# A change to a kernel

A Trainium2 kernel in raw Bass for eight cores. Each change is traced through the code before it is run; then its result is given, and at the end why.

## The inputs

From the reference program:

~~~python
D_MODEL = 1024
BATCH = 8
SEQ = 2048
DEPTH = 1
N_HEADS_A = 4
HEAD_QK = 64
HEAD_V = 2 * HEAD_QK
ATTN_WIDTH = N_HEADS_A * HEAD_V
Q_BLOCK = 128
CONV_WIDTH = 512
CONV_KERNEL = 31
Q_COLS = N_HEADS_A * 2 * HEAD_QK
K_COLS = N_HEADS_A * 2 * HEAD_QK
V_COLS = ATTN_WIDTH
GLU_COLS = 2 * CONV_WIDTH
GATE_COLS = 2 * D_MODEL
IN_COLS = Q_COLS + K_COLS + V_COLS + GLU_COLS + GATE_COLS
D_FF = ((8 * D_MODEL + 3 * 256 - 1) // (3 * 256)) * 256
N_BUCKETS = 32
MAX_EXACT = 16
MAX_DISTANCE = 128
EPS = 1e-6
NEG_INF = -1e30
def setup_inputs(seed: int = 0) -> dict:
    key = jax.random.key(seed)
    ks = jax.random.split(key, 24)
    f = jnp.float32
    nrm = lambda k, shape, s: jax.random.normal(k, shape, f) * s
    L, D = DEPTH, D_MODEL
    return {
        'x': nrm(ks[0], (BATCH, SEQ, D), 1.0),
        'c': nrm(ks[1], (BATCH, D), 1.0),
        'w_ada': nrm(ks[2], (L, D, 6 * D), D ** -0.5),
        'b_ada': nrm(ks[3], (L, 6 * D), 0.02),
        'norm1_g': 1.0 + nrm(ks[4], (L, D), 0.02),
        'norm2_g': 1.0 + nrm(ks[5], (L, D), 0.02),
        'final_g': 1.0 + nrm(ks[6], (D,), 0.02),
        'w_in': nrm(ks[7], (L, D, IN_COLS), D ** -0.5),
        'lambda_q1': nrm(ks[8], (L, HEAD_QK), 0.1),
        'lambda_k1': nrm(ks[9], (L, HEAD_QK), 0.1),
        'lambda_q2': nrm(ks[10], (L, HEAD_QK), 0.1),
        'lambda_k2': nrm(ks[11], (L, HEAD_QK), 0.1),
        'rel_bias': nrm(ks[12], (N_BUCKETS, N_HEADS_A), 0.5),
        'attn_sub_g': 1.0 + nrm(ks[13], (L, HEAD_V), 0.02),
        'w_o_attn': nrm(ks[14], (L, ATTN_WIDTH, D), ATTN_WIDTH ** -0.5),
        'conv_w': nrm(ks[15], (L, CONV_KERNEL, CONV_WIDTH), CONV_KERNEL ** -0.5),
        'conv_b': nrm(ks[16], (L, CONV_WIDTH), 0.02),
        'conv_ln_g': 1.0 + nrm(ks[17], (L, CONV_WIDTH), 0.02),
        'conv_ln_b': nrm(ks[18], (L, CONV_WIDTH), 0.02),
        'w_o_conv': nrm(ks[19], (L, CONV_WIDTH, D), CONV_WIDTH ** -0.5),
        'b_o_conv': nrm(ks[20], (L, D), 0.02),
        'w_out': nrm(ks[21], (L, D, D), D ** -0.5),
        'w_ffn_in': nrm(ks[22], (L, D, 2 * D_FF), D ** -0.5),
        'w_ffn_out': nrm(ks[23], (L, D_FF, D), D_FF ** -0.5),
    }
~~~

## The kernel

This version passes the check below. Parts that the changes do not touch are left out, as marked.

~~~python
import math
from contextlib import ExitStack
import numpy as np
import concourse.bass as bass
import concourse.mybir as mybir
from concourse.bass_utils import run_bass_kernel_spmd
F32 = mybir.dt.float32
BF16 = mybir.dt.bfloat16
U8 = mybir.dt.uint8
AF = mybir.ActivationFunctionType
ALU = mybir.AluOpType
AX = mybir.AxisListType
S = 2048
D = 1024
NT = 16
# ... lines 16 to 19 left out
EPS = 1e-6
ARENA = 207 * 1024
KB = 1024
# ... lines 23 to 25 left out
        self.sem = sem
# ... lines 27 to 30 left out
    def up(self, *point, by=1):
        self.n += by
        self.points[point] = self.n
        return by
    def at(self, *point):
        if self.known is None:
            return 1
        return self.known[self.name][point]
# ... lines 39 to 41 left out
        self.met = {}
    def wait_ge(self, sig, value):
        if self.met.get(sig.name, 0) < value:
            self.e.wait_ge(sig.sem, value)
            self.met[sig.name] = value
class Banks:
    def __init__(self, place):
        self.out = {}
        self.place = place
# ... lines 51 to 53 left out
    def ring(self, *group):
        b = self.first + self.n % self.of
# ... lines 56 to 61 stand in the diff
        return before
def _esize(dt):
    return mybir.dt.size(dt)
K_BADA, K_N1, K_N2, K_BOC, K_G, K_B31, K_CB, K_LG, K_LB = 128, 176, 184, 192, 200, 201, 205, 221, 237
K_MASK, K_BLK, K_ALL = 253, 285, 413
# ... lines 67 to 87 left out
NS = len(STEPS)
CHUNK_END = {g: h * 8 + c for g, (h, c, p) in enumerate(STEPS) if p == c}
def fill_table():
    glu = lambda h: [('G', h, m, w) for m in range(4) for w in (3, 2)]
    qk = lambda h: [('Q', h, w, c) for w in range(2) for c in range(4)]
    conv = lambda h: [('C', h, gl) for gl in range(4)]
    units = (glu(0) + qk(1) + conv(0) + glu(1) + qk(2) + glu(2) + qk(3) + conv(1) + glu(3) + conv(2) + conv(3))
    assert 2 * len(units) == NS
# ... lines 96 to 104 stand in the diff
    def din(name, shape):
# ... lines 106 to 108 left out
    wada_d = din("w_adaT", [48, 128, D])
# ... lines 110 to 121 left out
    win3 = win_d.rearrange("(kc p) n -> p kc n", p=128)
# ... lines 123 to 127 left out
    out4 = out_d.rearrange("(t r m) d -> t m r d", m=4, r=32)
    sigs, place = {}, {}
    with ExitStack() as es:
        mem = es.enter_context(nc.sbuf_tensor("mem", [128, ARENA], U8))
        ps = es.enter_context(nc.psum_tensor("ps", [128, 4096], F32))
        def sig(name):
            sigs[name] = Sig(es.enter_context(nc.semaphore(name)), name, known)
            return sigs[name]
        d_cols, d_c, d_lam, d_fg, d_bias = sig("d_cols"), sig("d_c"), sig("d_lam"), sig("d_fg"), sig("d_bias")
# ... lines 137 to 146 stand in the diff
        d_fw = [sig("d_fw%d" % i) for i in range(2)]
        d_wo = [sig("d_wo%d" % i) for i in range(2)]
        d_out = [sig("d_out%d" % i) for i in range(2)]
        po_set, po_rs, po_step = sig("po_set"), sig("po_rs"), sig("po_step")
        po_xs, po_wb, po_pw, po_cs = sig("po_xs"), sig("po_wb"), sig("po_pw"), sig("po_cs")
        pe_gt, pe_tr, pe_v = sig("pe_gt"), sig("pe_tr"), sig("pe_v")
        pe_q, pe_glu, pe_s, pe_av = sig("pe_q"), sig("pe_glu"), sig("pe_s"), sig("pe_av")
        pe_conv, pe_an, pe_ln = sig("pe_conv"), sig("pe_an"), sig("pe_ln")
# ... lines 155 to 167 stand in the diff
        def at_bank(*group):
            return place[group] if known is None else known["place"][group]
        def V(off, dt, *shape, parts=128):
            n = 1
            for s_ in shape:
                n *= s_
            ap = mem[0:parts, off:off + n * _esize(dt)].bitcast(dt)
            if len(shape) == 2:
                ap = ap.rearrange("p (a b) -> p a b", b=shape[1])
            elif len(shape) == 3:
                ap = ap.rearrange("p (a b c) -> p a b c", b=shape[1], c=shape[2])
            return ap
        def bank(b):
            return ps[:, b * 512:(b + 1) * 512]
# ... lines 182 to 189 left out
        c_cols = V(alloc(K_ALL * 4), F32, K_ALL)
        ident_f = c_cols[:, 0:128]
        bada = c_cols[:, K_BADA:K_BADA + 48]
        n1g, n2g = c_cols[:, K_N1:K_N1 + 8], c_cols[:, K_N2:K_N2 + 8]
# ... lines 194 to 196 left out
        blk = c_cols[:, K_BLK:K_BLK + 128]
        taps = V(alloc(16 * 36 * 4), F32, 16, 36)
# ... lines 199 to 202 left out
        ada = V(alloc(48 * 4), F32, 48)
        A1 = V(alloc(32), F32, 8)
        A2 = V(alloc(32), F32, 8)
# ... lines 206 to 210 left out
        EB = V(alloc(4 * 256 * 2), BF16, 4, 256)
# ... lines 212 to 221 stand in the diff
        tvC, rsC = [V(alloc(64), F32, 16) for _ in range(2)]
        epi = [[V(alloc(32), F32, 2) for _ in range(6)] for _ in range(3)]
# ... lines 224 to 231 left out
        o_UG = alloc(2 * 4160)
        o_WB = alloc(4 * 2304)
        o_WIN = alloc(16 * KB)
        o_TMP = alloc(20 * KB)
# ... lines 236 to 254 left out
        US = [V(o_US + i * 4096, BF16, 4, 512) for i in range(2)]
        USt = [u.rearrange("p m (t n) -> p t m n", t=4) for u in US]
        UG = [V(o_UG + i * 4160, BF16, 4, 520) for i in range(2)]
        WB = [V(o_WB + i * 2304, BF16, 36, 32) for i in range(4)]
        WIN = [V(o_WIN + i * 8192, BF16, 8, 512) for i in range(2)]
        oS = [V(o_TMP + i * 2080, F32, 4, 129) for i in range(3)]
        ant = [V(o_TMP + 6240 + i * 512, BF16, 2, 128) for i in range(3)]
        gluT = [V(o_TMP + 8 * KB + i * 2048, F32, 512) for i in range(2)]
        csq = V(o_TMP + 12 * KB, F32, 512)
        junk_2 = V(o_TMP + 14 * KB, BF16, 1024)
        cs1 = V(o_TMP + 16 * KB, F32, 512)
        cs2 = V(o_TMP + 18 * KB, F32, 512)
        YT = V(o_V, BF16, 8, S)
        assert o_V + 32 * KB <= o_PT
        WG = [V(o_WIN + i * 2048, BF16, 8, 128) for i in range(4)]
        WOA = V(o_WIN + 8 * KB, BF16, 4, D)
# ... lines 271 to 277 stand in the diff
        ln_th = [V(o_TMP + i * KB, F32, 512) for i in (12, 16)]
        ln_zp = THF
# ... lines 280 to 285 stand in the diff
        FW = [V(o_UG, BF16, 8, 512), V(o_WB, BF16, 8, 512)]
# ... lines 287 to 293 left out
        OUTS = [V(o_AN + 12 * KB, F32, 1024), V(o_F + 6144, F32, 1024)]
# ... lines 295 to 297 left out
            return [st * 128, 512 + st * 128, 1536 + st * 128, 2048 + st * 128]
# ... lines 299 to 306 stand in the diff
            q = Waits(e)
            banks = Banks(place)
            def claim(b, s_, *point):
                before = banks.take(b, s_, *point)
                if before is not None:
                    q.wait_ge(before[0], before[0].at(*before[1]))
# ... lines 313 to 340 left out
            def unit_part(unit, half):
# ... lines 342 to 372 left out
                else:
                    gl = unit[2]
                    w = WB[(4 * st + gl) % 4].rearrange("p (q m) c -> p q (m c)", m=4)
                    for s_ in (range(5) if half == 0 else range(5, 9)):
                        I = e.matmul(bank(b), lhsT=w[:, s_, :], rhs=UG[st % 2][:, gl, s_:s_ + 512],
                                     start=(s_ == 0), stop=(s_ == 8))
                    if half:
                        I.then_inc(pe_conv.sem, pe_conv.up(4 * st + gl))
# ... lines 381 to 387 stand in the diff
                I.then_inc(pe_an.sem, pe_an.up(k))
# ... lines 389 to 440 left out
            late_tails = [TAIL[g] for g in range(NS + SK, NSLOT) if g in TAIL]
# ... lines 442 to 448 stand in the diff
                    I = e.matmul(bank(ba), lhsT=WG[f % 4][:, kc, :], rhs=HT[:, kc, m * 512:(m + 1) * 512],
# ... lines 450 to 508 stand in the diff
                                 start=(c == 0), stop=(c == 3))
                I.then_inc(pe_gate.sem, pe_gate.up('c', f, m))
# ... lines 511 to 534 left out
            for hf in range(2):
                q.wait_ge(ac_ht, ac_ht.at(2, hf * 4 + 3))
                q.wait_ge(dv_ht, dv_ht.at(2, hf * 4 + 3))
                for g in range(11):
# ... lines 539 to 541 left out
                    for fi in range(2):
                        f = 2 * g + fi
                        for tcx in range(2):
# ... lines 545 to 548 left out
                            for kc in range(8):
                                I = e.matmul(bank(ba), lhsT=w[:, kc, fi * 128:(fi + 1) * 128], rhs=H2T[:, kc, sl],
                                             start=(kc == 0), stop=(kc == 7))
                            I.then_inc(pe_ff1.sem, pe_ff1.up(hf, f, tcx, 0))
                            for kc in range(8):
# ... lines 554 to 559 stand in the diff
                for nq in range(4):
                    k = hf * 4 + nq
                    q.wait_ge(d_wo[k % 2], d_wo[k % 2].at(k))
                    for t in range(8):
                        b = banks.ring('ff2', hf, nq, t)
                        claim(b, dv_x2, 'w', hf, nq, t)
                        for f in range(NF):
                            I = e.matmul(bank(b)[:, 0:256], lhsT=ACTT[f][:, t * 128:(t + 1) * 128],
# ... lines 568 to 575 left out
        def _(e):
# ... lines 577 to 602 left out
            for h in range(NH):
                e.activation(out=EB[:, h, :], in_=bias_t[:, h, :], func=AF.Exp,
                             bias=negb31[:, h:h + 1], scale=1.0).then_inc(ac_eb.sem, ac_eb.up(h))
            q.wait_ge(dv_set, dv_set.at('lams'))
            e.activation(out=lams[:, 2:4], in_=lams[:, 0:2], func=AF.Exp).then_inc(ac_lam.sem, ac_lam.up())
            for g in range(NSLOT):
                if g - 3 in CHUNK_END:
# ... lines 610 to 617 stand in the diff
                    if unit[0] == 'G' and unit[3] == 3:
                        _, st, m, _w = unit
                        q.wait_ge(pe_glu, pe_glu.at(st, m, 3))
                        if st or m >= 2:
                            q.wait_ge(dv_u, dv_u.at(*((st, m - 2) if m >= 2 else (st - 1, m + 2))))
                        e.activation(out=gluT[m % 2], in_=bank(at_bank(*unit)), func=AF.Tanh,
                                     scale=0.5).then_inc(ac_glu.sem, ac_glu.up(st, m))
                if g < NS:
# ... lines 626 to 630 left out
                    e.activation(out=PT[g % 4][:, :, 0:n], in_=two_banks(g)[:, :, 0:n], func=AF.Exp,
                                 scale=0.125).then_inc(ac_p.sem, ac_p.up(g))
                if g - 4 in CHUNK_END:
                    k = CHUNK_END[g - 4]
# ... lines 635 to 642 stand in the diff
                    q.wait_ge(dv_u2, dv_u2.at(g - 2))
                e.activation(out=ln_th[g % 2], in_=ln_xn[g % 2], func=AF.Tanh, bias=lnhalf[:, 16 + g:17 + g],
                             scale=lnhalf[:, g:g + 1])
                e.activation(out=ln_zp[g % 2], in_=ln_xn[g % 2], func=AF.Identity, bias=lnhalf[:, 16 + g:17 + g],
                             scale=lnhalf[:, g:g + 1]).then_inc(ac_ln.sem, ac_ln.up(g))
            for it in range(32):
                f, m = GA[it]
                q.wait_ge(pe_gate, pe_gate.at('ga', f, m))
                if it >= 3:
# ... lines 652 to 658 stand in the diff
                    e.activation(out=ln_rstd, in_=ln_rstd, func=AF.Exp,
                                 scale=-0.5).then_inc(ac_var.sem, ac_var.up('rstd'))
                if LN_AT.get(it - 1, 16) < 16:
                    ln_act(LN_AT[it - 1])
            for it in range(32):
                f, m = GA[it]
                q.wait_ge(pe_gate, pe_gate.at('gc', f, m))
# ... lines 666 to 671 left out
                             scale=0.5).then_inc(ac_gate.sem, ac_gate.up('gc', f, m))
# ... lines 673 to 733 left out
        def _(e):
            q = Waits(e)
            def step(I):
                I.then_inc(dv_step.sem, dv_step.up())
            q.wait_ge(d_cols, d_cols.at())
            e.tensor_copy(out=ident_b, in_=ident_f).then_inc(dv_set.sem, dv_set.up('ident'))
            e.tensor_scalar(out=negb31, in0=c_cols[:, K_B31:K_B31 + 4], scalar1=-1.0, scalar2=None,
# ... lines 741 to 747 stand in the diff
                                   op1=ALU.mult).then_inc(dv_c.sem, dv_c.up())
# ... lines 749 to 770 left out
            def ada_col(i, src, junk):
                q.wait_ge(dv_ada, dv_ada.n)
                e.scalar_tensor_tensor(out=junk, in0=src, scalar=0.5, in1=cbc, op0=ALU.mult,
                                       op1=ALU.mult, accum_out=ada[:, i:i + 1]).then_inc(dv_ada.sem, dv_ada.up(i))
# ... lines 775 to 820 left out
            def near(g):
# ... lines 822 to 826 left out
                if p == c:
                    e.tensor_tensor(out=pt[:, :, 0:256], in0=pt[:, :, 0:256], in1=ebn, op=ALU.mult)
                    e.tensor_tensor(out=pt[:, :, 256:384], in0=pt[:, :, 256:384], in1=ebn[:, :, 0:128],
                                    op=ALU.mult).then_inc(dv_p.sem, dv_p.up(g))
                else:
                    e.tensor_tensor(out=pt[:, :, 256:384], in0=pt[:, :, 256:384], in1=ebn[:, :, 128:256],
# ... lines 833 to 845 stand in the diff
                                            op1=ALU.mult))
                q.wait_ge(dv_step, dv_step.n)
                for s_ in range(2):
# ... lines 849 to 862 stand in the diff
                e.tensor_copy(out=ANv[:, h, c * 256:(c + 1) * 256], in_=bank_bf(at_bank('an', k))[:, 0:256]).then_inc(
                    dv_an.sem, dv_an.up(k))
# ... lines 865 to 872 left out
            for g in range(NSLOT):
# ... lines 874 to 882 left out
                if 0 <= g - 1 < NS and STEPS[g - 1][2] >= STEPS[g - 1][1] - 1:
                    near(g - 1)
                if g - 3 in CHUNK_END:
# ... lines 886 to 909 stand in the diff
                q.wait_ge(ac_var, ac_var.at('rstd'))
                if g < 16:
# ... lines 912 to 915 left out
                    q.wait_ge(dv_step, dv_step.n)
                    e.tensor_tensor(out=xn, in0=xn, in1=ln_rstd, op=ALU.mult).then_inc(dv_ln.sem, dv_ln.up('xn', g))
                if g >= 2:
# ... lines 919 to 941 stand in the diff
                    I = e.tensor_scalar(out=gdiag[kc], in0=ident_f, scalar1=ada[:, c0 + kc:c0 + kc + 1],
                                        scalar2=None, op0=ALU.mult)
                I.then_inc(dv_gt.sem, dv_gt.up('dg', i))
            def gt_ev(i):
                dst, scl = (gt1bc, 0.5) if i < 3 else (gt2bc, 1.0)
                q.wait_ge(pe_gt, pe_gt.at(i))
                e.tensor_scalar(out=dst[:, (i - 1) % 2 * 512:((i - 1) % 2 + 1) * 512], in0=bank(at_bank('gt', i)),
                                scalar1=scl, scalar2=None, op0=ALU.mult).then_inc(dv_gt.sem, dv_gt.up('bc', i))
            for it in range(32):
                f, m = GA[it]
                q.wait_ge(ac_gate, ac_gate.at('ga', f, m))
                q.wait_ge(pe_gate, pe_gate.at('a', f, m))
# ... lines 954 to 962 stand in the diff
                if it in LN_AT:
                    ln_dve(LN_AT[it])
            for it in range(32):
# ... lines 966 to 968 left out
                step(e.scalar_tensor_tensor(out=tg_ring[it % 2], in0=tg_ring[it % 2], scalar=1.0, in1=cvb_ring[it % 2],
                                            op0=ALU.add, op1=ALU.mult))
# ... lines 971 to 976 stand in the diff
                k = hf * 8 + t
                pr = k // 2
                q.wait_ge(pe_tr, pe_tr.at(2, k))
                q.wait_ge(dv_set, dv_set.at('A2'))
                if hf:
                    q.wait_ge(pe_ff1, pe_ff1.at(0, NF - 1, 1, 1))
                pb = bank_bf(at_bank('tr2', pr, 1)).rearrange("p (a b) -> p a b", b=256)
                c0 = (t - 1) * 128
                for kc in range(4, 8):
# ... lines 986 to 992 stand in the diff
                    sl = slice(n * 512, (n + 1) * 512)
# ... lines 994 to 1010 left out
            for hf in range(2):
                for f in range(NF):
                    for tcx in range(2):
# ... lines 1014 to 1022 left out
                            q.wait_ge(pe_ff2, pe_ff2.at(0, 3, 7))
                        e.scalar_tensor_tensor(out=ACTT[f][:, sl], in0=th, scalar=0.5,
# ... lines 1025 to 1030 stand in the diff
                    for t in range(8):
                        tg_ = hf * 8 + t
# ... lines 1033 to 1052 left out
        def _(e):
# ... lines 1054 to 1093 left out
            def load_stage_w(st):
# ... lines 1095 to 1098 left out
                    q.wait_ge(pe_glu, pe_glu.at(st - 2, 3, 2))
                    q.wait_ge(pe_q, pe_q.at(st - 2, 1, 3))
# ... lines 1101 to 1109 stand in the diff
                norm1(t)
# ... lines 1111 to 1113 left out
            for i in range(2):
                I = e.memset(UG[i][:, :, 0:8], 0.0)
            I.then_inc(po_set.sem, po_set.up('UG'))
            load_stage_w(1)
            def taps_w(g):
# ... lines 1119 to 1121 left out
                else:
                    q.wait_ge(ac_eb, ac_eb.at(3))
                    q.wait_ge(ac_ss, ac_ss.at(1, 15))
                    q.wait_ge(dv_ada, dv_ada.at(15))
                e.tensor_tensor(out=WB[g % 4], in0=taps[:, g, :].unsqueeze(2).broadcast_to([128, 36, 32]),
                                in1=mask.unsqueeze(1).broadcast_to([128, 36, 32]),
# ... lines 1128 to 1136 stand in the diff
                    po_pw.sem, po_pw.up(k))
# ... lines 1138 to 1147 left out
                                op=ALU.mult).then_inc(po_cs.sem, po_cs.up('sq', g))
# ... lines 1149 to 1181 left out
            def load_fw(k):
# ... lines 1183 to 1186 left out
                    q.wait_ge(pe_ff1, pe_ff1.at(k0 // 11, 2 * (k0 % 11) + 1, 1, 1))
# ... lines 1188 to 1195 stand in the diff
                    d_fw[s_].sem, d_fw[s_].up(k, by=16))
# ... lines 1197 to 1236 left out
        def _(e):
# ... lines 1238 to 1252 left out
            e.dma_start(out=bias_t, in_=bias_d.rearrange("p (h q) -> p h q", q=256)).then_inc(
                d_bias.sem, d_bias.up(by=16))
            e.dma_start(out=lamr, in_=bass.AP(lam_d.tensor, 0, [[0, 128], [1, 256]])).then_inc(
                d_lam.sem, d_lam.up(by=16))
# ... lines 1257 to 1303 stand in the diff
_NC_CACHE = {}
# ... lines 1305 to 1308 left out
def kernel(x, c, w_ada, b_ada, norm1_g, norm2_g, final_g, w_in,
# ... lines 1310 to 1316 left out
        _NC_CACHE['nc'] = build_nc()
# ... lines 1318 to 1324 stand in the diff
    cols = np.concatenate([np.eye(128, dtype=np.float32), col(b_ada), col(norm1_g), col(norm2_g), col(b_o_conv),
                           col(attn_sub_g), np.broadcast_to(f(rel_bias)[31:32], (128, 4)), ccol(conv_b),
                           ccol(conv_ln_g), ccol(conv_ln_b), one32, blk], axis=1)
    table = np.concatenate([f(rel_bias), np.full((1, 4), -30000.0, np.float32)])
# ... lines 1329 to 1335 stand in the diff
        "lam4": np.ascontiguousarray(lam4), "bias": np.ascontiguousarray(bias), "w_o_attn": f(w_o_attn)[0],
# ... lines 1337 to 1346 left out
~~~

## The check

Each version is built for the chip and then run in the instruction-level simulator with its race detector on. The run must end, and the outputs must be finite and agree with the reference within bounds. A version can fail by a data race, a semaphore race, a deadlock, NaN or inf, wrong values, a read of memory that it has not written, or a refusal by the build. The simulator fills memory that was never written with NaN and refuses most reads of bytes that still belong to an earlier tile. The race detector takes semaphore waits and drains, with what follows from them, as order. Queue order serves between TensorE's matmuls and transposes, except in the row-tile case below; on another engine it does not order a compute instruction's write after an earlier compute instruction's read, whatever the distance. It also counts as data races, when nothing orders them, two engines on one PSUM bank and 32-partition quadrant, reads included; two matmuls from different row tiles of one tiling mode into one bank and quadrant; and two Pool instructions in which different Q7 cores both read or both write the same 16 partitions, the cores being counted from each operand's start partition. A wait on an engine's compute instruction covers its earlier compute instructions. Most reads of SBUF or PSUM bytes last written under another tensor's name are refused, padding included.

## Change 1, to the kernel above

~~~diff
--- before.py
+++ after.py
@@ -56,6 +56,9 @@
         self.n += 1
         self.place[group] = b
         return b
+    def put(self, b, *group):
+        self.place[group] = b
+        return b
     def take(self, b, sig, *point):
         before = self.out.get(b)
         self.out[b] = (sig, point)
@@ -96,9 +99,11 @@
     at = {g: [(units[g // 2], g % 2)] for g in range(NS)}
     return at, {2 * i + 1: [u] for i, u in enumerate(units)}
 FILL, DONE = fill_table()
-TAIL = {g + 9: k for g, k in CHUNK_END.items()}
-NSLOT = NS + 14
-ADA2 = {36 * (i // 8) + 12 + 3 * (i % 8): 16 + i for i in range(32)}
+TAIL = {g + 11: k for g, k in CHUNK_END.items()}
+NSLOT = NS + 16
+ADA2 = {36 * (i // 2) + 18 + 12 * (i % 2): 16 + i for i in range(8)}
+ADA_C = {2 * i: 24 + i for i in range(16)}
+ADA_F = {2 + 2 * i: 40 + i for i in range(8)}
 WB_AT = {g: i for i, g in enumerate((6, 12, 18, 24, 44, 52, 60, 68, 114, 117, 120, 123, 131, 133, 135, 137))}
 def program(known):
     nc = bass.Bass("TRN2", target_bir_lowering=False)
@@ -137,10 +142,10 @@
         d_taps = sig("d_taps")
         d_x = [sig("d_x%d" % i) for i in range(8)]
         d_wa = [sig("d_wa%d" % i) for i in range(8)]
-        d_wb = [sig("d_wb%d" % i) for i in range(3)]
+        d_wb = [sig("d_wb%d" % i) for i in range(2)]
         d_win = [sig("d_win%d" % i) for i in range(2)]
         d_ug = [sig("d_ug%d" % i) for i in range(2)]
-        d_u2 = [sig("d_u2%d" % i) for i in range(8)]
+        d_u2 = [sig("d_u2%d" % i) for i in range(4)]
         d_wg = [sig("d_wg%d" % i) for i in range(4)]
         d_woa, d_woc, d_wout = sig("d_woa"), sig("d_woc"), sig("d_wout")
         d_x1 = [sig("d_xr%d" % i) for i in range(16)]
@@ -155,13 +160,12 @@
         pe_gate, pe_wout, pe_ff1, pe_ff2 = sig("pe_gate"), sig("pe_wout"), sig("pe_ff1"), sig("pe_ff2")
         ac_c, ac_ss, ac_ht = sig("ac_c"), sig("ac_ss"), sig("ac_ht")
         ac_lam, ac_eb, ac_glu, ac_p, ac_o = sig("ac_lam"), sig("ac_eb"), sig("ac_glu"), sig("ac_p"), sig("ac_o")
-        ac_sq = sig("ac_sq")
+        ac_sq, ac_ant = sig("ac_sq"), sig("ac_ant")
         ac_ln, ac_var, ac_gate, ac_ff = sig("ac_ln"), sig("ac_var"), sig("ac_gate"), sig("ac_ff")
         dv_step = sig("dv_step")
         dv_c, dv_ada, dv_gt, dv_set, dv_v, dv_ht, dv_xs = (sig("dv_c"), sig("dv_ada"), sig("dv_gt"), sig("dv_set"),
                                                           sig("dv_v"), sig("dv_ht"), sig("dv_xs"))
-        dv_q, dv_u, dv_p, dv_d, dv_ant, dv_an = (sig("dv_q"), sig("dv_u"), sig("dv_p"), sig("dv_d"), sig("dv_ant"),
-                                                sig("dv_an"))
+        dv_q, dv_u, dv_p, dv_d, dv_an = sig("dv_q"), sig("dv_u"), sig("dv_p"), sig("dv_d"), sig("dv_an")
         dv_conv, dv_ln, dv_u2, dv_y = sig("dv_conv"), sig("dv_ln"), sig("dv_u2"), sig("dv_y")
         dv_x1, dv_act, dv_x2, dv_out = sig("dv_x1"), sig("dv_act"), sig("dv_x2"), sig("dv_out")
         block = es.enter_context(nc.Block())
@@ -212,10 +216,9 @@
         gcol = V(alloc(32), F32, 1)
         o_rows = alloc(3 * 4096)
         gt1bc, gt2bc, fgbc = [V(o_rows + i * 4096, F32, 1024) for i in range(3)]
-        WADB = [V(o_rows + i * 4096, F32, 1024) for i in range(3)]
+        cbc = fgbc
         o_THF = alloc(4096)
         THF = [V(o_THF + i * 2048, F32, 512) for i in range(2)]
-        cbc = V(o_THF, F32, 1024)
         ssA, tvA, rsA = [V(alloc(64), F32, 16) for _ in range(3)]
         ssB, tvB, rsB = [V(alloc(64), F32, 16) for _ in range(3)]
         ssC = V(alloc(256), F32, 16, 4)
@@ -271,7 +274,8 @@
         WOC = V(o_WB, BF16, 4, D)
         U2 = V(o_PT, BF16, 4, S)
         U2t = V(o_PT, BF16, 4, S).rearrange("p c (m t b r) -> p c t b m r", m=4, t=4, b=4)
-        U2g = [V(o_UG + i * 1024, BF16, 512) for i in range(8)]
+        U2s = [V(o_UG + i * 4096, BF16, 4, 512) for i in range(2)]
+        U2g = [U2s[i // 4][:, i % 4, :] for i in range(8)]
         ln_mean, ln_rstd = V(o_TMP, F32, 512), V(o_TMP + 2 * KB, F32, 512)
         ln_xn = [V(o_TMP + (4 + 2 * i) * KB, F32, 512) for i in range(2)]
         ta_ring = [V(o_TMP + i * KB, F32, 512) for i in (8, 10, 14)]
@@ -280,6 +284,8 @@
         gdiag = [V(o_TMP + 18 * KB + i * 512, F32, 128) for i in range(4)]
         tg_ring = [V(o_TMP + i * 2048, F32, 512) for i in range(2)]
         cvb_ring = [V(o_TMP + 4 * KB + i * 2048, F32, 512) for i in range(2)]
+        wadc = [V(o_TMP + (8 + 4 * i) * KB, F32, 1024) for i in range(2)]
+        junk_c = V(o_TMP + 16 * KB, BF16, 1024)
         WOUT = V(o_AN, BF16, 8, D)
         X1 = [V(o_ACC + i * 4096, F32, 1024) for i in range(8)] + [V(o_HT + i * 4096, F32, 1024) for i in range(8)]
         H2T = V(o_PT, BF16, 8, 1024)
@@ -299,8 +305,13 @@
         def two_banks(g):
             b = g % 2 * 2
             return ps[:, b * 512:(b + 2) * 512].rearrange("p (j c) -> p j c", c=512)
-        LN_AT = {8 + i * 4 // 3: i for i in range(18)}
-        GT_AT = {7: 0, 9: 1, 11: 2, 13: 3, 15: 4}
+        def wadb(i):
+            if i < 24:
+                return (gt1bc, gt2bc)[i % 2]
+            return wadc[i % 2] if i < 40 else gt2bc
+        LN_AT = {6 + i * 4 // 3: i for i in range(18)}
+        GT_AT = {9: 1, 11: 2}
+        GT_F = {19: 3, 20: 4}
         GA = [(f, m) for f in range(8) for m in range(4)]
         @block.tensor
         def _(e):
@@ -381,7 +392,7 @@
             def attn_tail(k):
                 b = banks.ring('an', k)
                 claim(b, dv_an, k)
-                q.wait_ge(dv_ant, dv_ant.at(k))
+                q.wait_ge(ac_ant, ac_ant.at(k))
                 pb = bank_bf(b).rearrange("p (a b) -> p a b", b=128)
                 for s_ in range(2):
                     I = e.transpose(out=pb[:, s_, :], in_=ant[k % 3][:, s_, :], identity=ident_b)
@@ -442,7 +453,7 @@
             banks.first, banks.of = 0, 8
             def gate_a(it):
                 f, m = GA[it]
-                ba = banks.ring('ga', f, m)
+                ba = banks.put(it % 4, 'ga', f, m)
                 claim(ba, ac_gate, 'ga', f, m)
                 q.wait_ge(d_wg[f % 4], d_wg[f % 4].at(f))
                 for kc in range(8):
@@ -450,59 +461,57 @@
                                  start=(kc == 0), stop=(kc == 7))
                 I.then_inc(pe_gate.sem, pe_gate.up('ga', f, m))
             def gt_item(i):
-                if i == 0:
-                    return
-                b = banks.ring('gt', i)
+                b = banks.put(7, 'gt', i) if i < 3 else banks.ring('gt', i)
                 claim(b, dv_gt, 'bc', i)
                 q.wait_ge(dv_gt, dv_gt.at('dg', i))
                 q.wait_ge(po_set, po_set.at('ones'))
                 for kc in range(4):
                     I = e.matmul(bank(b)[:, kc * 128:(kc + 1) * 128], lhsT=ones_f, rhs=gdiag[kc], start=True, stop=True)
                 I.then_inc(pe_gt.sem, pe_gt.up(i))
-            for it in range(4):
+            for it in range(3):
                 gate_a(it)
             for k in late_tails:
                 attn_tail(k)
             q.wait_ge(dv_set, dv_set.at('WOA'))
             for it in range(32):
                 f, m = GA[it]
-                if it + 4 < 32:
-                    gate_a(it + 4)
-                bo = banks.ring('a', f, m)
+                if it + 3 < 32:
+                    gate_a(it + 3)
+                bo = banks.put(4 + it % 3, 'a', f, m)
                 claim(bo, dv_y, 'a', f, m)
                 q.wait_ge(dv_an, dv_an.at(NH * 8 - 1))
                 for c in range(4):
                     I = e.matmul(bank(bo), lhsT=WOA[:, c, f * 128:(f + 1) * 128], rhs=ANv[:, c, m * 512:(m + 1) * 512],
                                  start=(c == 0), stop=(c == 3))
                 I.then_inc(pe_gate.sem, pe_gate.up('a', f, m))
-                if it == 5:
-                    bs, bq = banks.ring('sum'), banks.ring('sq')
-                    claim(bs, dv_ln, 'var')
-                    claim(bq, dv_ln, 'var')
+                if it in (3, 4):
+                    what = 'sum' if it == 3 else 'sq'
+                    b = banks.put(7, what)
+                    claim(b, dv_ln, what)
                     q.wait_ge(po_cs, po_cs.at(15))
-                    e.matmul(bank(bs), lhsT=blk, rhs=cs1, start=True, stop=True)
-                    e.matmul(bank(bq), lhsT=blk, rhs=cs2, start=True, stop=True).then_inc(pe_ln.sem, pe_ln.up())
+                    e.matmul(bank(b), lhsT=blk, rhs=cs1 if it == 3 else cs2, start=True,
+                             stop=True).then_inc(pe_ln.sem, pe_ln.up(what))
                 if it in GT_AT:
                     gt_item(GT_AT[it])
             def gate_c(it):
                 f, m = GA[it]
-                bc_ = banks.ring('gc', f, m)
+                bc_ = banks.put(it % 4, 'gc', f, m)
                 claim(bc_, ac_gate, 'gc', f, m)
                 q.wait_ge(d_wg[f % 4], d_wg[f % 4].at(8 + f))
                 for kc in range(8):
                     I = e.matmul(bank(bc_), lhsT=WG[f % 4][:, kc, :], rhs=HT[:, kc, m * 512:(m + 1) * 512],
                                  start=(kc == 0), stop=(kc == 7))
                 I.then_inc(pe_gate.sem, pe_gate.up('gc', f, m))
-            for it in range(4):
+            for it in range(3):
                 gate_c(it)
             q.wait_ge(d_woc, d_woc.at())
-            for s_ in range(8):
-                q.wait_ge(d_u2[s_], d_u2[s_].at(8 + s_))
+            for st in range(4):
+                q.wait_ge(d_u2[st], d_u2[st].at())
             for it in range(32):
                 f, m = GA[it]
-                if it + 4 < 32:
-                    gate_c(it + 4)
-                bv = banks.ring('c', f, m)
+                if it + 3 < 32:
+                    gate_c(it + 3)
+                bv = banks.put(4 + it % 4, 'c', f, m)
                 claim(bv, ac_gate, 'cv', f, m)
                 for c in range(4):
                     I = e.matmul(bank(bv), lhsT=WOC[:, c, f * 128:(f + 1) * 128], rhs=U2t[:, c, m],
@@ -554,6 +563,8 @@
                                 I = e.matmul(bank(bu), lhsT=w[:, kc, 256 + fi * 128:256 + (fi + 1) * 128],
                                              rhs=H2T[:, kc, sl], start=(kc == 0), stop=(kc == 7))
                             I.then_inc(pe_ff1.sem, pe_ff1.up(hf, f, tcx, 1))
+                        if hf == 0 and f in GT_F:
+                            gt_item(GT_F[f])
                 nbg = list(range(10)) if hf == 0 else []
                 q.wait_ge(dv_act, dv_act.at(hf, NF - 1, 1, 1))
                 unit = 0
@@ -610,8 +621,8 @@
                     k = CHUNK_END[g - 3]
                     q.wait_ge(pe_av, pe_av.at(g - 3))
                     if k >= 3:
-                        q.wait_ge(dv_ant, dv_ant.at(k - 3))
-                        q.wait_ge(ac_sq, ac_sq.at(k - 3))
+                        q.wait_ge(ac_ant, ac_ant.at(k - 3))
+                        q.wait_ge(po_pw, po_pw.at(k - 3))
                     e.copy(out=oS[k % 3], in_=ps[:, 2048:3072].rearrange("p (s c) -> p s c", c=256)[:, :, 0:129]).then_inc(
                         ac_o.sem, ac_o.up(k))
                 for unit in DONE.get(g - 1, ()):
@@ -635,8 +646,17 @@
                     q.wait_ge(dv_d, dv_d.at(k))
                     for s_ in range(2):
                         I = e.activation(out=oS[k % 3][:, 2 + s_, 0:128], in_=oS[k % 3][:, s_, 0:128], func=AF.Square,
-                                         accum_out=epi[k % 3][3][:, s_:s_ + 1])
+                                         scale=1.0 / math.sqrt(128 * EPS), accum_out=epi[k % 3][3][:, s_:s_ + 1])
                     I.then_inc(ac_sq.sem, ac_sq.up(k))
+                if g - 7 in CHUNK_END:
+                    k = CHUNK_END[g - 7]
+                    q.wait_ge(po_pw, po_pw.at(k))
+                    if k >= 3:
+                        q.wait_ge(pe_an, pe_an.at(k - 3))
+                    for s_ in range(2):
+                        I = e.activation(out=ant[k % 3][:, s_, :], in_=oS[k % 3][:, s_, 0:128], func=AF.Identity,
+                                         scale=epi[k % 3][5][:, s_:s_ + 1])
+                    I.then_inc(ac_ant.sem, ac_ant.up(k))
             def ln_act(g):
                 q.wait_ge(dv_ln, dv_ln.at('xn', g))
                 if g >= 2:
@@ -652,7 +672,7 @@
                     q.wait_ge(dv_y, dv_y.at('a', *GA[it - 3]))
                 e.activation(out=ta_ring[it % 3], in_=bank(at_bank('ga', f, m)), func=AF.Tanh,
                              scale=0.5).then_inc(ac_gate.sem, ac_gate.up('ga', f, m))
-                if it == 7:
+                if it == 5:
                     q.wait_ge(dv_ln, dv_ln.at('var'))
                     e.activation(out=ln_rstd, in_=ln_rstd, func=AF.Ln).then_inc(ac_var.sem, ac_var.up('ln'))
                     q.wait_ge(ac_var, ac_var.at('ln'))
@@ -741,7 +761,7 @@
                             op0=ALU.mult).then_inc(dv_set.sem, dv_set.up('b31'))
             e.tensor_scalar(out=lnhalf, in0=c_cols[:, K_LG:K_LG + 32], scalar1=0.5, scalar2=None,
                             op0=ALU.mult).then_inc(dv_set.sem, dv_set.up('ln'))
-            e.tensor_scalar(out=gcol, in0=c_cols[:, K_G:K_G + 1], scalar1=0.8 * math.sqrt(128.0), scalar2=None,
+            e.tensor_scalar(out=gcol, in0=c_cols[:, K_G:K_G + 1], scalar1=0.8 / math.sqrt(EPS), scalar2=None,
                             op0=ALU.mult).then_inc(dv_set.sem, dv_set.up('gcol'))
             q.wait_ge(ac_c, ac_c.at())
             e.scalar_tensor_tensor(out=cbc, in0=th_c, scalar=1.0, in1=cbc, op0=ALU.add,
@@ -833,13 +853,9 @@
                                     op=ALU.mult).then_inc(dv_p.sem, dv_p.up(g))
             def combine(k):
                 o1, o2 = oS[k % 3][:, 0:2, :], oS[k % 3][:, 2:4, :]
-                r2, rho, ep = epi[k % 3][0:3]
+                r2, rho = epi[k % 3][0:2]
                 q.wait_ge(ac_o, ac_o.at(k))
                 q.wait_ge(dv_set, dv_set.at('lam'))
-                if k >= 3:
-                    q.wait_ge(po_pw, po_pw.at(k - 3))
-                e.scalar_tensor_tensor(out=ep, in0=o1[:, :, 128], scalar=128 * EPS, in1=o1[:, :, 128], op0=ALU.mult,
-                                       op1=ALU.mult)
                 step(e.reciprocal(out=r2, in_=o2[:, :, 128]))
                 q.wait_ge(dv_step, dv_step.n)
                 step(e.scalar_tensor_tensor(out=rho, in0=o1[:, :, 128], scalar=neglam[:, 0:1], in1=r2, op0=ALU.mult,
@@ -849,14 +865,6 @@
                     I = e.scalar_tensor_tensor(out=o1[:, s_, 0:128], in0=o2[:, s_, 0:128], scalar=rho[:, s_:s_ + 1],
                                                in1=o1[:, s_, 0:128], op0=ALU.mult, op1=ALU.add)
                 I.then_inc(dv_d.sem, dv_d.up(k))
-            def attn_norm(k):
-                q.wait_ge(po_pw, po_pw.at(k))
-                if k >= 3:
-                    q.wait_ge(pe_an, pe_an.at(k - 3))
-                for s_ in range(2):
-                    I = e.tensor_scalar(out=ant[k % 3][:, s_, :], in0=oS[k % 3][:, s_, 0:128],
-                                        scalar1=epi[k % 3][5][:, s_:s_ + 1], scalar2=None, op0=ALU.mult)
-                I.then_inc(dv_ant.sem, dv_ant.up(k))
             def an_ev(k):
                 q.wait_ge(pe_an, pe_an.at(k))
                 h, c = k // 8, k % 8
@@ -886,24 +894,25 @@
                     combine(CHUNK_END[g - 3])
                 if g in ADA2:
                     i = ADA2[g]
-                    q.wait_ge(d_wb[i % 3], d_wb[i % 3].at(i))
-                    ada_col(i, WADB[i % 3], junk_2)
-                if g - 7 in CHUNK_END:
-                    attn_norm(CHUNK_END[g - 7])
+                    q.wait_ge(d_wb[i % 2], d_wb[i % 2].at(i))
+                    ada_col(i, wadb(i), junk_2)
                 if g == NS:
                     q.wait_ge(d_woa, d_woa.at())
                     e.tensor_scalar(out=WOA, in0=WOA, scalar1=gcol[:, 0:1], scalar2=None,
                                     op0=ALU.mult).then_inc(dv_set.sem, dv_set.up('WOA'))
-            def ln_stats():
-                q.wait_ge(pe_ln, pe_ln.at())
-                bs, bq = at_bank('sum'), at_bank('sq')
-                step(e.tensor_scalar(out=ln_mean, in0=bank(bs), scalar1=1.0 / 512, scalar2=None, op0=ALU.mult))
-                q.wait_ge(dv_step, dv_step.n)
-                step(e.tensor_tensor(out=ln_rstd, in0=ln_mean, in1=ln_mean, op=ALU.mult))
-                q.wait_ge(dv_step, dv_step.n)
-                step(e.scalar_tensor_tensor(out=ln_rstd, in0=bank(bq), scalar=1.0 / 512, in1=ln_rstd, op0=ALU.mult,
-                                            op1=ALU.subtract))
-                q.wait_ge(dv_step, dv_step.n)
+            def ln_mu():
+                q.wait_ge(pe_ln, pe_ln.at('sum'))
+                e.tensor_scalar(out=ln_mean, in0=bank(at_bank('sum')), scalar1=1.0 / 512, scalar2=None,
+                                op0=ALU.mult).then_inc(dv_ln.sem, dv_ln.up('sum'))
+                q.wait_ge(dv_ln, dv_ln.at('sum'))
+                e.tensor_tensor(out=ln_rstd, in0=ln_mean, in1=ln_mean, op=ALU.mult).then_inc(
+                    dv_ln.sem, dv_ln.up('mu2'))
+            def ln_var():
+                q.wait_ge(pe_ln, pe_ln.at('sq'))
+                q.wait_ge(dv_ln, dv_ln.at('mu2'))
+                e.scalar_tensor_tensor(out=ln_rstd, in0=bank(at_bank('sq')), scalar=1.0 / 512, in1=ln_rstd,
+                                       op0=ALU.mult, op1=ALU.subtract).then_inc(dv_ln.sem, dv_ln.up('sq'))
+                q.wait_ge(dv_ln, dv_ln.at('sq'))
                 e.tensor_scalar(out=ln_rstd, in0=ln_rstd, scalar1=EPS, scalar2=None,
                                 op0=ALU.add).then_inc(dv_ln.sem, dv_ln.up('var'))
             def ln_dve(g):
@@ -919,23 +928,23 @@
                     k = g - 2
                     q.wait_ge(ac_ln, ac_ln.at(k))
                     if k >= 8:
-                        q.wait_ge(d_u2[k % 8], d_u2[k % 8].at(k - 8))
+                        q.wait_ge(d_u2[k // 4 - 2], d_u2[k // 4 - 2].at())
                     else:
                         q.wait_ge(pe_conv, pe_conv.at(15))
                     e.scalar_tensor_tensor(out=U2g[k % 8], in0=ln_th[k % 2], scalar=1.0, in1=ln_zp[k % 2], op0=ALU.add,
                                            op1=ALU.mult).then_inc(dv_u2.sem, dv_u2.up(k))
+            def ada_bias(c0, c1):
+                q.wait_ge(dv_ada, dv_ada.at(c1 - 1))
+                e.tensor_tensor(out=ada[:, c0:c1], in0=ada[:, c0:c1], in1=bada[:, c0:c1],
+                                op=ALU.add).then_inc(dv_ada.sem, dv_ada.up('b', c0))
+                q.wait_ge(dv_ada, dv_ada.at('b', c0))
             def gt_item(i):
-                if i == 0:
-                    q.wait_ge(dv_ada, dv_ada.at(47))
-                    e.tensor_tensor(out=ada[:, 16:48], in0=ada[:, 16:48], in1=bada[:, 16:48],
-                                    op=ALU.add).then_inc(dv_ada.sem, dv_ada.up('b'))
-                    q.wait_ge(dv_ada, dv_ada.at('b'))
-                    e.scalar_tensor_tensor(out=A2, in0=ada[:, 32:40], scalar=1.0, in1=n2g, op0=ALU.add,
-                                           op1=ALU.mult).then_inc(dv_set.sem, dv_set.up('A2'))
-                    return
                 c0 = (0, 16, 20, 40, 44)[i]
-                q.wait_ge(dv_ada, dv_ada.at('b'))
-                q.wait_ge(pe_ln, pe_ln.at())
+                if i == 1:
+                    q.wait_ge(pe_ln, pe_ln.at('sq'))
+                    ada_bias(16, 24)
+                elif i == 3:
+                    ada_bias(40, 48)
                 if i >= 2:
                     q.wait_ge(pe_gt, pe_gt.at(i - 1))
                 for kc in range(4):
@@ -954,9 +963,11 @@
                 e.scalar_tensor_tensor(out=YT[:, f, m * 512:(m + 1) * 512], in0=ta_ring[it % 3], scalar=1.0,
                                        in1=bank(at_bank('a', f, m)), op0=ALU.add,
                                        op1=ALU.mult).then_inc(dv_y.sem, dv_y.up('a', f, m))
-                if it == 6:
-                    ln_stats()
-                if it - 1 in GT_AT and GT_AT[it - 1] >= 1:
+                if it == 3:
+                    ln_mu()
+                if it == 4:
+                    ln_var()
+                if it - 1 in GT_AT:
                     gt_ev(GT_AT[it - 1])
                 if it + 1 in GT_AT:
                     gt_item(GT_AT[it + 1])
@@ -971,6 +982,13 @@
                 q.wait_ge(dv_step, dv_step.n)
                 e.tensor_tensor(out=YT[:, f, sl], in0=YT[:, f, sl], in1=tg_ring[it % 2],
                                 op=ALU.add).then_inc(dv_y.sem, dv_y.up('c', f, m))
+                if it in ADA_C:
+                    i = ADA_C[it]
+                    q.wait_ge(d_wb[i % 2], d_wb[i % 2].at(i))
+                    ada_col(i, wadb(i), junk_c)
+            ada_bias(24, 40)
+            e.scalar_tensor_tensor(out=A2, in0=ada[:, 32:40], scalar=1.0, in1=n2g, op0=ALU.add,
+                                   op1=ALU.mult).then_inc(dv_set.sem, dv_set.up('A2'))
             def norm2_ev(hf, t):
                 if t % 2 == 0:
                     return
@@ -986,7 +1004,6 @@
                     I = e.tensor_scalar(out=H2T[:, kc, c0:c0 + 256], in0=pb[:, kc - 4, :],
                                         scalar1=A2[:, kc:kc + 1], scalar2=S2t[:, kc:kc + 1], op0=ALU.mult, op1=ALU.add)
                 I.then_inc(dv_ht.sem, dv_ht.up(2, pr))
-            q.wait_ge(dv_gt, dv_gt.at('bc', 4))
             for t in range(NT):
                 q.wait_ge(d_x1[t], d_x1[t].at())
                 for n in range(2):
@@ -1025,6 +1042,14 @@
                                                in1=bank(at_bank('fu', hf, f, tcx)), op0=ALU.mult,
                                                op1=ALU.mult).then_inc(dv_act.sem, dv_act.up(hf, f, tcx, 1))
                         k += 1
+                    if hf == 0 and f in ADA_F:
+                        i = ADA_F[f]
+                        q.wait_ge(d_wb[i % 2], d_wb[i % 2].at(i))
+                        ada_col(i, wadb(i), junk_c)
+                    if hf == 0 and f - 1 in GT_F:
+                        gt_ev(GT_F[f - 1])
+                    if hf == 0 and f + 1 in GT_F:
+                        gt_item(GT_F[f + 1])
                 nbg = list(range(10)) if hf == 0 else []
                 unit = 0
                 for nq in range(4):
@@ -1101,9 +1126,10 @@
                 for i, c0 in enumerate(win_parts(st)):
                     e.dma_start(out=WIN[s_][:, :, i * 128:(i + 1) * 128], in_=win3[:, :, c0:c0 + 128]).then_inc(
                         d_win[s_].sem, d_win[s_].up(st, by=16))
-            e.dma_start(out=WIN[1], in_=win3[:, :, 1024:1536]).then_inc(d_win[1].sem, d_win[1].up('v', by=16))
             for t in range(4):
                 norm1(t)
+            q.wait_ge(dv_ada, dv_ada.at(11))
+            e.dma_start(out=WIN[1], in_=win3[:, :, 1024:1536]).then_inc(d_win[1].sem, d_win[1].up('v', by=16))
             q.wait_ge(dv_c, dv_c.at())
             e.memset(VA[:, :, :, 128:130], 1.0).then_inc(po_set.sem, po_set.up('VA'))
             for t in range(4, NT):
@@ -1128,9 +1154,13 @@
                                 op=ALU.mult).then_inc(po_wb.sem, po_wb.up(g))
             def attn_power(k):
                 ep, ss, mm, pw = epi[k % 3][2:6]
+                l1 = oS[k % 3][:, 0:2, 128]
+                q.wait_ge(ac_o, ac_o.at(k))
+                if k >= 3:
+                    q.wait_ge(ac_ant, ac_ant.at(k - 3))
+                e.tensor_tensor(out=ep, in0=l1, in1=l1, op=ALU.mult).then_inc(po_step.sem, po_step.up())
+                q.wait_ge(po_step, po_step.n)
                 q.wait_ge(ac_sq, ac_sq.at(k))
-                if k >= 3:
-                    q.wait_ge(dv_ant, dv_ant.at(k - 3))
                 e.tensor_tensor(out=mm, in0=ss, in1=ep, op=ALU.add).then_inc(po_step.sem, po_step.up())
                 q.wait_ge(po_step, po_step.n)
                 e.tensor_tensor(out=pw, in0=mm, in1=neghalf.broadcast_to([128, 2]), op=ALU.pow).then_inc(
@@ -1188,8 +1218,8 @@
                 elif k == 1:
                     q.wait_ge(pe_gate, pe_gate.at('c', 7, 3))
                 else:
-                    for i in range(8):
-                        q.wait_ge(d_u2[i], d_u2[i].at(8 + i))
+                    for st in range(4):
+                        q.wait_ge(d_u2[st], d_u2[st].at())
                 e.dma_start(out=FW[s_][:, :, 0:256], in_=wfi3[:, :, g * 256:(g + 1) * 256]).then_inc(
                     d_fw[s_].sem, d_fw[s_].up('h', k, by=16))
                 e.dma_start(out=FW[s_][:, :, 256:512], in_=wfi3[:, :, DFF + g * 256:DFF + (g + 1) * 256]).then_inc(
@@ -1257,47 +1287,59 @@
             e.dma_start(out=taps, in_=wsc_d.rearrange("p (g s) -> p g s", s=36)).then_inc(
                 d_taps.sem, d_taps.up(by=16))
             def load_wb(i):
-                if i >= 19:
-                    q.wait_ge(dv_ada, dv_ada.at(i - 3))
-                e.dma_start(out=WADB[i % 3], in_=wada_d[i]).then_inc(d_wb[i % 3].sem, d_wb[i % 3].up(i, by=16))
-            for i in range(16, 19):
-                load_wb(i)
+                if i in (18, 19, 20, 21, 22, 23, 26, 27) or 28 <= i < 40:
+                    q.wait_ge(dv_ada, dv_ada.at(i - 2))
+                elif i in (24, 25):
+                    q.wait_ge(dv_u2, dv_u2.at(15))
+                    q.wait_ge(dv_y, dv_y.at('a', 7, 3))
+                elif i == 40:
+                    q.wait_ge(dv_ada, dv_ada.at(23))
+                elif i > 40:
+                    q.wait_ge(dv_ada, dv_ada.at(i - 1))
+                e.dma_start(out=wadb(i), in_=wada_d[i]).then_inc(d_wb[i % 2].sem, d_wb[i % 2].up(i, by=16))
+            load_wb(16)
+            load_wb(17)
             for g in range(NSLOT):
-                if g - 1 in ADA2 and ADA2[g - 1] + 3 < 48:
-                    load_wb(ADA2[g - 1] + 3)
+                if g - 1 in ADA2 and ADA2[g - 1] + 2 < 24:
+                    load_wb(ADA2[g - 1] + 2)
                 for unit in DONE.get(g - 1, ()):
                     if unit[0] == 'G' and unit[2:] == (3, 2):
                         st = unit[1]
                         q.wait_ge(dv_u, dv_u.at(st, 3))
                         if st >= 2:
                             q.wait_ge(pe_conv, pe_conv.at(4 * (st - 2) + 3))
-                        for gl in range(4):
-                            for m in range(4):
-                                e.dma_start(out=UG[st % 2][m * 32:(m + 1) * 32, gl, 8:520],
-                                            in_=US[st % 2][gl * 32:(gl + 1) * 32, m, :]).then_inc(
-                                    d_ug[st % 2].sem, d_ug[st % 2].up(st, by=16))
-            for k in range(16):
-                q.wait_ge(dv_u2, dv_u2.at(k))
+                        for m in range(4):
+                            e.dma_start(out=UG[st % 2][m * 32:(m + 1) * 32, :, 8:520], in_=US[st % 2][:, m, :]).then_inc(
+                                d_ug[st % 2].sem, d_ug[st % 2].up(st, by=16))
+            for st in range(4):
+                q.wait_ge(dv_u2, dv_u2.at(4 * st + 3))
                 for m in range(4):
-                    e.dma_start(out=U2[k % 4 * 32:(k % 4 + 1) * 32, k // 4, m * 512:(m + 1) * 512],
-                                in_=U2g[k % 8][m * 32:(m + 1) * 32, :]).then_inc(
-                        d_u2[k % 8].sem, d_u2[k % 8].up(k, by=16))
+                    e.dma_start(out=U2[:, st, m * 512:(m + 1) * 512], in_=U2s[st % 2][m * 32:(m + 1) * 32, :, :]).then_inc(
+                        d_u2[st].sem, d_u2[st].up(by=16))
             def load_x1(t):
                 e.dma_start(out=X1[t], in_=x_d[t * 128:(t + 1) * 128, :]).then_inc(
                     d_x1[t].sem, d_x1[t].up(by=16))
+            for t in range(4):
+                load_x1(t)
+            load_wb(24)
+            load_wb(25)
+            for t in range(4, 8):
+                load_x1(t)
+                load_wb(2 * t + 18)
+                load_wb(2 * t + 19)
+            for i in range(34, 40):
+                load_wb(i)
+            q.wait_ge(pe_gate, pe_gate.at('gc', 7, 3))
+            for t in range(8, NT):
+                load_x1(t)
+            for i in range(40, 48):
+                load_wb(i)
             q.wait_ge(dv_ada, dv_ada.at(47))
             e.dma_start(out=fgbc, in_=bass.AP(fg_d.tensor, 0, [[0, 128], [1, D]])).then_inc(
                 d_fg.sem, d_fg.up(by=16))
-            for t in range(8):
-                load_x1(t)
-            q.wait_ge(pe_gate, pe_gate.at('gc', 7, 3))
-            for t in range(8, NT):
-                load_x1(t)
             for t in range(NT):
                 q.wait_ge(dv_out, dv_out.at(t))
-                for m in range(4):
-                    e.dma_start(out=out4[t, m], in_=OUTS[t % 2][m * 32:(m + 1) * 32, :]).then_inc(
-                        d_out[t % 2].sem, d_out[t % 2].up(t, by=16))
+                e.dma_start(out=out4[t], in_=OUTS[t % 2]).then_inc(d_out[t % 2].sem, d_out[t % 2].up(t, by=16))
             q.wait_ge(d_out[0], d_out[0].at(14))
             q.wait_ge(d_out[1], d_out[1].at(15))
     return nc, {**{name: s_.points for name, s_ in sigs.items()}, "place": place}
@@ -1318,7 +1360,7 @@
     nc = _NC_CACHE['nc']
     lam4 = np.concatenate([f(lambda_q1)[0], f(lambda_k1)[0], f(lambda_q2)[0], f(lambda_k2)[0]])[None, :]
     col = lambda a: f(a).reshape(-1, 128).T
-    ccol = lambda a: np.tile(f(a).reshape(16, 32).T, (4, 1))
+    ccol = lambda a: np.tile(f(a).reshape(4, 32, 4).transpose(1, 0, 2).reshape(32, 16), (4, 1))
     one32 = np.zeros((128, 32), np.float32)
     one32[np.arange(128), np.arange(128) % 32] = 0.5
     blk = (np.arange(128)[:, None] // 32 == np.arange(128)[None, :] // 32).astype(np.float32)
@@ -1329,7 +1371,7 @@
     bias = table[_bias_index()].transpose(0, 2, 1).reshape(128, 4 * 256)
     w_adaT = f(w_ada)[0].T.reshape(48, 128, D)
     cw = np.concatenate([f(conv_w)[0], np.zeros((1, 512), np.float32)])[_tap_index()]
-    taps = cw.reshape(4, 9, 4, 16, 32).transpose(0, 4, 3, 1, 2).reshape(128, 16 * 36)
+    taps = cw.reshape(4, 9, 4, 4, 32, 4).transpose(0, 4, 3, 5, 1, 2).reshape(128, 16 * 36)
     shared = {
         "w_adaT": np.ascontiguousarray(w_adaT), "cols": np.ascontiguousarray(cols),
         "taps": np.ascontiguousarray(taps), "final_g": f(final_g).reshape(1, D), "w_in": f(w_in)[0],
~~~

### Trace

1. Hunks in order.
 - `Banks.put` names a bank directly. `TAIL` moves from +9 to +11, `NSLOT` is NS+16, and `ADA2` is split into `ADA2`, `ADA_C`, `ADA_F`.
 - `d_wb` becomes 2 semaphores and `d_u2` 4; `ac_ant` replaces `dv_ant`. `cbc` moves onto `fgbc`.
 - `U2s` regroups `U2g`; `wadc` sits at o_TMP+8/12 KB, `junk_c` at +16 KB.
 - PE gates use fixed banks: ga 0-3, a 4-6, bank 7 for sum/sq/gt, gc 0-3, c 4-7. `gt_item` 3 and 4 go into the FFN.
 - ACT takes the attention norm, with a new Square scale and `gcol`; Pool forms `ep`.
 - LN statistics split into `ln_mu`/`ln_var`, and `ada_bias` runs in three parts.
 - The V weight load is delayed; the glu, U2 and output DMAs merge; the host permutes `ccol` and `taps`.

2. Norm algebra. Old: 0.8·sqrt(128)·(ss+128·EPS·l²)^-½. New: Square at scale 1/sqrt(128·EPS) gives ss/(128·EPS); adding l² and taking pow -½ gives sqrt(128·EPS)/sqrt(ss+128·EPS·l²), and times 0.8/sqrt(EPS) the same value. `ant` is near 1e-3, ordinary for bf16.

3. Epilogue reuse, k against k-3. Does `e.copy(out=oS[k % 3]...` overwrite live data? It waits `ac_ant.at(k-3)` (the last `oS` read) and `po_pw.at(k-3)`. `po_pw` follows `ac_sq`, which follows `dv_d`, so DVE's reads of o2, r2 and rho are covered for `combine(k)`, which waits `ac_o.at(k)`. Pool's write of `ep` waits `ac_o(k)` and `ac_ant(k-3)`; the latter implies `po_pw(k-3)`, so `ep`, `mm` and `pw` are free. Pool touches SBUF only.

4. Self-waits on ACT, taking chunks to run in (h, c) order with c+1 steps. Chunk 7 ends at 35, 8 at 36, 9 at 38, 10 at 41. Copy(10) at slot 44 needs ant(7), slot 42. Copy(3) at slot 12 needs ant(0), slot 7. Ant(10) at slot 48 needs pe_an(7), PE slot 46. The last ant(31) is slot 150, below NSLOT 160. No cycle.

5. Late tails. PE issues ga(0..2) in banks 0-2, then `attn_tail` takes `banks.ring`, perhaps one of those banks. That claim waits on `ac_gate`, which follows ACT's slot loop. ACT's slots need dv_d(31), made at DVE slot 146. Tail 30 is slot 146 and tail 31 slot 154. A cycle needs `an_ev(30)` to block DVE ahead of `combine(31)`. The an_ev slot, SK and the ring count are left out; an evacuation after its tail's slot lands past 146. Nothing printed makes a cycle.

6. Gate-a banks. At it=3 PE writes 'sum' in bank 7; at it=4 'sq' claims it on `dv_ln` 'sum', posted by `ln_mu` at DVE it=3. At it=9 gt(1) claims it on 'sq'; at 11 gt(2) claims it on 'bc',1, posted at DVE it=10. DVE's `gt_item(1)` at it=8 waits pe_ln 'sq', which frees cs2 under gdiag. ACT posts ga(5) before it waits for 'var', which DVE makes at it=4, so DVE's it=5 is not held. `ln_mean` overlays `oS`, and pe_ln 'sum' comes after PE's wait on ac_ant(31). Gate-c claims follow the same pattern with lead 3 and four banks.

7. Ada rows. i=16..23 alternate gt1bc/gt2bc; load(18) waits dv_ada(16). `gt_ev(1)` writes gt1bc after `ada_bias(16,24)` waited dv_ada(23). Load(24), load(25) wait dv_u2(15) and dv_y('a',7,3), which frees ln_th and ta_ring. `ada_col(24)` writes junk_c (old ln_th[1]) after d_wb[0].at(24), hence after dv_u2(15). Load(28) waits 26. The last of this series, load(39), waits 37. Row 40 goes to gt2bc after dv_ada(23), and 41..47 each wait for i-1. `fgbc` is loaded after dv_ada(47), so `cbc` stays intact.

8. SP order. Loads 24 and 25 come after the four U2 groups; 26..33 interleave with x1 rows 4..7; 34..39 follow, then the wait on gc(7,3). DVE consumes 24 at it=0 and 39 at it=30. No SP wait precedes what DVE needs. Columns 40..47 fall at f=2..16.

9. FFN gates. DVE gt_item(3) at f=18, PE after f=19, gt_ev(3) at DVE f=20; gt_item(4) at DVE f=19 waits pe_gt(3); gt_ev(4) at f=21. Ring positions from gt3=0: f20 1-4, gt4 5, f21 6-9; position 8 waits 'bc',3, made at f=20 without f21. No cycle.

10. The removed `q.wait_ge(dv_gt, dv_gt.at('bc', 4))`: are DVE's own reads ordered? The Trainium skill says the DRAIN does not make a same-engine read-after-write safe, so a wait is needed. gt1bc: gate-c waits on `dv_step` come after gt_ev(2). gt2bc columns 0-511: gt_ev(3) precedes dv_act(0,21,1,1), which PE awaits before ff2. Columns 512-1023: gt_ev(4) follows that act, but nq=0 and 1 use the lower half, and within 8 ring groups PE claims gt4's bank on 'bc',4. A pe_ff2 wait for nq=2 therefore covers it.

11. Channel order. Destination `UG[m*32:..., :, 8:520]` walks (r, gl, n), source `US[:, m, :]` walks p, so p=4r+gl. `ccol` and `taps` index channel st·128+4r+gl, and U2 returns to p=4r+gl, matching natural WOC rows. Partitions step in dim 0 only on each SBUF side. The two sides have equal counts but different shapes ([32,4,512] against [128,512]). The Trainium skill speaks of a DMA's two slowest dims as separate sizes; the builder's own check is not printed.

12. U2 slots. k=8..11 write U2s[0] after d_u2[0].at()=64, k=12..15 U2s[1] after d_u2[1]; SP waits dv_u2(4·st+3). load_fw waits all four before reusing o_UG.

13. FFN scratch. junk_c at +16 KB and gdiag at +18 KB now live during the FFN. The FFN layout lines are left out; OUTS[1] at o_F+6144 is the only printed hint and names no overlap.

14. Forecast: every printed reuse has an ordering line. The riskiest new access is the gt2bc read after gt_ev(4), closed by PE's bank claim on 'bc',4. Left open are the reshaped DMA operands and the hidden FFN scratch. A pass is expected; a race on hidden scratch is the next likeliest.

Verdict before the run: it passes the check (chance of passing: 77 in 100).

### Result

The version failed with a semaphore race.

~~~text
SemaphoreRace: SP (I-12481) increments semaphore 122:d_wb0 from 192 to 208 and is not ordered after DVE (I-10370)'s wait for it >= 192, which can be met by SP (I-12469) (incremented it to 192) and also by this update: on hardware the wait may pass after either.
~~~

## Why change 1 failed

Another version passed the same check. Against the failing version:

~~~diff
--- before.py
+++ after.py
@@ -1293,7 +1293,7 @@
                     q.wait_ge(dv_u2, dv_u2.at(15))
                     q.wait_ge(dv_y, dv_y.at('a', 7, 3))
                 elif i == 40:
-                    q.wait_ge(dv_ada, dv_ada.at(23))
+                    q.wait_ge(dv_ada, dv_ada.at(38))
                 elif i > 40:
                     q.wait_ge(dv_ada, dv_ada.at(i - 1))
                 e.dma_start(out=wadb(i), in_=wada_d[i]).then_inc(d_wb[i % 2].sem, d_wb[i % 2].up(i, by=16))
~~~

`load_wb` puts every even row on `d_wb[0]`, 16 counts each. Row 16 makes 16, row 38 makes (38-14)/2·16 = 192, row 40 makes 208. DVE waits for 192 at it=28 of the gate loop (`ADA_C` maps 28 to row 38), before `ada_col(38, ...)`.

SP issues row 40 after `dv_ada.at(23)`, long since met, and `pe_gate.at('gc', 7, 3)`. PE issues gate_c(31) in its it=28, behind ACT's bank releases and not behind DVE's use of row 38. Load 39 gives only `dv_ada.at(37)`. Nothing therefore puts DVE's wait for 192 before the increment to 208, as the message says. The buffers differ (`wadc[0]` and `gt2bc`), so no data access of these two rows collides.

The repair's `dv_ada.at(38)` is posted by the DVE instruction behind that wait, so row 40 is issued only afterwards. That cures the fault. Later rows wait for `i - 1`.

The deciding rule is the message's. The DMA page adds that two DMAs in flight on one semaphore can fill each other's count early, so a chip could let DVE read `wadc[0]` before row 38 has landed. Between the two loads SP waits for `dv_ada.at(37)` and for gc(7,3) and issues row 39 and eight rows of x, which leaves row 38 time to land, but nothing printed makes it land first; this was not run.

The trace in hindsight. Step 7 stopped short: "Row 40 goes to gt2bc after dv_ada(23), and 41..47 each wait for i-1." That sentence is true of the code, but it asked only whether the destination was free. The semaphore, cut from three to two in the same change, was never counted across the switch from `i - 2` to `at(23)`. Setting row 38 (192) beside row 40 (208) on `d_wb[0]`, then asking which SP wait implies DVE's `ada_col(38)`, would have shown that none does.

Step 8 saw the gc(7,3) wait but used it only against deadlock. It does not order DVE's wait either. The step's "No SP wait precedes what DVE needs" is too broad: that very wait stands before rows 40 to 47, though it makes no deadlock. The kernel before the change had `q.wait_ge(dv_ada, dv_ada.at(i - 3))` with `i % 3` semaphores, so every load followed the use of the previous row on its semaphore.

Step 14's "every printed reuse has an ordering line" was false for the semaphore. The doubts left in steps 11 and 13, on reshaped DMA operands and FFN scratch, did not stop the passing version, which keeps both.

To carry over. When a DMA ring's buffers change midway but its semaphores carry on, check for each load that its issue follows the consumer's wait for the previous load on that same semaphore, or that load's completion, separately from whether the destination is free.
